# A change to a kernel

A Trainium2 kernel in raw Bass. Each change is traced through the code before it is run; then its result is given, and at the end why.

## The inputs

From the reference program:

~~~python
D_MODEL = 2048
BATCH = 1
SEQ = 512
DEPTH = 2
GRID_W = 64
HEAD_DIM = 128
A_HEADS = 8
A_KV_HEADS = 2
B_HEADS = 4
B_Q_LORA = 512
B_KV_LORA = 256
B_NOPE = 128
B_ROPE = 64
B_V = 128
C_HEADS = 4
WIN_ROWS = 8
WIN_COLS = 16
D_MIX = A_HEADS * HEAD_DIM + B_HEADS * B_V + C_HEADS * HEAD_DIM
Q_BLOCK = 128
ROPE_THETA = 10000.0
NORM_EPS = 1e-6
IN_SPLITS = (
    A_HEADS * HEAD_DIM,
    A_KV_HEADS * HEAD_DIM,
    A_KV_HEADS * HEAD_DIM,
    A_HEADS * HEAD_DIM,
    B_Q_LORA,
    B_KV_LORA,
    B_ROPE,
    B_HEADS * B_V,
    C_HEADS * HEAD_DIM,
    C_HEADS * HEAD_DIM,
    C_HEADS * HEAD_DIM,
    C_HEADS * HEAD_DIM,
)
D_IN = sum(IN_SPLITS)
D_MIX_2 = D_MODEL
EPS = 1e-6
SWA_HEAD_DIM = 64
SWA_HEADS = D_MIX_2 // 2 // SWA_HEAD_DIM
SWA_KV_HEADS = 4
SWA_GROUP = SWA_HEADS // SWA_KV_HEADS
SWA_WIDTH = SWA_HEADS * SWA_HEAD_DIM
SWA_KV_WIDTH = SWA_KV_HEADS * SWA_HEAD_DIM
WINDOW = 128
ROT_DIM = SWA_HEAD_DIM // 4
ROPE_THETA_2 = 500000.0
SG_GROUPS = 8
def setup_inputs(seed=0):
    out = dict(first_inputs(seed))
    for name, value in second_inputs(seed + 1).items():
        if name != "x":
            out[name + "_2"] = value
    return out
def setup_inputs(seed=0):
    import zlib
    import numpy as np
    out = dict(_drawn_inputs(seed))
    spreads = {}
    factors = {'b_mod_2': 4.894,
     'g_post_2': 4.7,
     'swa_sinks_2': 37.338,
     'sg_b_2': 4.845,
     'sg_ln_g_2': 8.0,
     'sg_ln_b_2': 47.18,
     'gla_b_gate_2': 6.691,
     'gla_norm_g_2': 5.774}
    for name, (base, spread) in spreads.items():
        noise = np.random.default_rng([zlib.crc32(name.encode()), seed]).standard_normal(out[name].shape)
        drawn = base * np.exp(spread * noise) if base else spread * noise
        out[name] = __import__('jax').numpy.asarray(drawn.astype(out[name].dtype))
    for name, factor in factors.items():
        out[name] = (out[name] * factor).astype(out[name].dtype)
    return out
~~~

## The kernel

This version passes the check below. Parts that the changes do not touch are left out, as marked.

~~~python
from contextlib import ExitStack
import numpy as np
import concourse.bass as bass
from concourse import mybir
F32 = mybir.dt.float32
F32R = mybir.dt.float32r
I32 = mybir.dt.int32
ALU = mybir.AluOpType
ACT = mybir.ActivationFunctionType
AX = mybir.AxisListType
P = 128
SEQ = 512
TT = SEQ // P
DM = 2048
KC = DM // P
# ... lines 16 to 19 left out
NIN, NIN2 = 12, 11
# ... lines 21 to 24 left out
A_H, A_KV, B_H, C_H = 8, 2, 4, 4
B_Q, B_KV, B_NOPE, B_ROPE, B_V = 512, 256, 128, 64, 128
GRID_W = 64
# ... lines 28 to 33 left out
Y_B, Y_C = 1024, 1536
# ... lines 35 to 49 left out
    def __init__(self, sem, per, credit=0):
        self.sem, self.per, self.credit = sem, per, credit
        self.made = 0
    def at(self, blk, l, n):
        return l * self.per[blk] + (self.credit + n + (2 * self.per[0] if blk else 0))
# ... lines 55 to 59 left out
def tables():
    t = np.arange(SEQ)
    row, col = t // GRID_W, t % GRID_W
# ... lines 63 to 102 left out
def build(nc, io, only_first=False):
    with ExitStack() as ctx:
# ... lines 105 to 109 left out
        def sb(name, shape, dt=F32, at=None):
            size = int(np.prod(shape[1:])) * 4
            offset = place[0] if at is None else at
            t = nc.alloc_sbuf_tensor_at(name, shape, dt, offset=offset, align_bytes=4)
            if at is None:
                sb_at[name] = offset
                place[0] += size
                assert place[0] <= base + arena_bytes, (name, place[0] - base)
            return t
        ht_at = place[0]
        act_hi = sb("act_hi", [P, KC, SEQ], F32R)
        act_lo = sb("act_lo", [P, KC, SEQ], F32R)
        late = sb("late", [P, 2 * KC * SEQ], at=ht_at)
# ... lines 123 to 126 left out
        zone_at = place[0]
# ... lines 128 to 136 left out
        cols = sb("cols", [P, 96])
# ... lines 138 to 158 left out
        bnst = sb("bnst", [P, TT, 6], at=wmod_at + 2208)
        mv = sb("mv", [P, TT, 2], at=wmod_at + 2304)
        sums_s = sb("sums_s", [P, 4, 2], at=wmod_at + 2400)
        cgw = sb("cgw", [P, KC, G_RANK], at=wmod_at + 2432)
        cgw_hl = sb("cgw_hl", [P, KC, 2, G_RANK], F32R, at=wmod_at + 8 * PW)
        la_hi = sb("la_hi", [P, TT, 256], F32R, at=wmod_at + 12 * PW)
        assert sb_at["macc"] == wmod_at + 16 * PW
# ... lines 166 to 171 stand in the diff
            v = of[:, first:first + size]
            if len(shape) == 1:
                return v
            return v.rearrange(f"p ({' '.join(names)}) -> p {' '.join(names)}",
                               **{n: s for n, s in zip(names, shape)})
        xs = view(0, TT, DM)
        probs = view(PP, 4, SEQ)
        probsT = view(PP + 2048, 4, SEQ)
        tanh_tmp = view(ZT, 2, PW)
        tanh_c = view(PP + 1024, 2, PW)
        rpb_pad = view(ZV, RPB_P)
        bank = [ctx.enter_context(nc.psum_tensor(f"bank{i}", [P, 512], F32)) for i in range(8)]
# ... lines 184 to 191 left out
        CQ_BANK, CKV_BANK = [bank[4], bank[5], bank[6], bank[4]], [bank[5], bank[7]]
# ... lines 193 to 200 left out
        def count(name, per1, per2=None, credit=0):
            return Count(sem(name), (per1, per1 if per2 is None else per2), credit)
# ... lines 203 to 215 left out
        lin_free = [count(f"lin_free{t}", NP, NP2, credit=1) for t in range(TT)]
        xp_done = count("xp_done", 2 * KC)
        xp_hi = count("xp_hi", 2 * KC)
        xp_free = count("xp_free", 2 * KC, credit=4)
        J1, J2 = 40, 29
        job_done = count("job_done", J1, J2)
        job_ev = count("job_ev", J1, J2, credit=2)
        b_hi = count("b_hi", 1 + 3 * B_H, 0)
        cq_turned = count("cq_turned", 4, 0)
# ... lines 225 to 230 stand in the diff
        turn_done = count("turn_done", UNITS, PAIRS, credit=4)
        pt_done = count("pt_done", UNITS, PAIRS, credit=2)
        pv_done = count("pv_done", UNITS, PAIRS, credit=4)
        fin_done = count("fin_done", UNITS, PAIRS, credit=2)
        sq_new = count("sq_new", TT, TT)
        sq_done = count("sq_done", TT * NOUT, TT * NOUT, credit=1)
        tanh_done = count("tanh_done", 16, 16)
        prep = count("prep", 12, 22, credit=2 * TT)
        XR_READY, A_READY, BTM_READY, QPE_READY = 0, 1, 2, 3
# ... lines 240 to 242 left out
        b_in = count("b_in", 16 * 3, 0)
# ... lines 244 to 280 left out
        mod_landed = [count(f"mod_landed{s}", 16 * NIN * KC // 4, 0) for s in range(2)]
        mod_used = count("mod_used", NIN * KC, 0, credit=4)
        mod_sum = count("mod_sum", NIN, 0, credit=1)
        mod_ev = count("mod_ev", NIN, 0, credit=1)
        mod_row = count("mod_row", 16 * NIN, 0, credit=1)
        dve_link = count("dve_link", DVE_LINKS1, DVE_LINKS2)
        aside = {}
        def apart(eng):
            if eng not in aside:
                aside[eng] = sem(f"aside{len(aside)}")
            eng.sem_inc(aside[eng], 1)
        block = ctx.enter_context(nc.Block())
        qT_c, kT_c, v_c = view(ZT, C_H, SEQ), view(ZK, C_H, SEQ), view(ZV, TT, PW)
        g_c = view(ZQ, C_H, GM, GRID_W)
        q_a, kv_a = view(ZQ, TT, A_H * HD), view(ZV, TT, 2 * A_KV * HD)
        qT_a, kT_a = view(ZT, 4, SEQ), view(ZK, A_KV, SEQ)
        cq_b, ckv_b = view(ZQ, TT, B_Q), view(ZV, TT, B_CKV_W)
# ... lines 298 to 304 stand in the diff
        knT_lo = act_hi[:, 0:4, :]
        qnT_hi, qnT_lo = act_hi[:, 6:10, :], act_hi[:, 10:14, :]
        kpT_hi, kpT_lo = act_hi[:, 14, :], act_hi[0:B_ROPE, 15, :]
        knT_hi = act_lo[:, 0:4, :]
        qpT_hl = act_lo[:, 4:8, :]
        qpe = view(12288, TT, B_H * B_ROPE, of=late)
        qpe_two = view(13312, TT, B_H, 2, B_ROPE, of=late)
        late_tmp = view(15360, 2, 2, 256, of=late)
        v_b, kpe_two = view(ZQ, TT, SEQ), view(ZQ + 2048, TT, 2, B_ROPE)
# ... lines 314 to 317 left out
        def tok(t):
            return slice(t * P, (t + 1) * P)
        def scores_c(h, t):
            return [(qT_c[:, h, tok(t)], kT_c[:, h, :])]
# ... lines 322 to 340 left out
        BR_B = dict(name="B", turn=TURN, begun=0, first=48, heads=B_H, scores=scores_b, v=lambda h, kt: v_b[:, kt, h * HD:(h + 1) * HD],
                    y=Y_B, j0=19)
        def turn_job(srcs, width, dst, scale=1.0):
            return ("turn", srcs, width, dst, scale)
        def mm_job(groups, n, dst, scale=1.0):
            return ("mm", groups, n, dst, scale)
        JOBS_C = [turn_job([view(PP + 2048, TT, PW)[:, t, h * HD:(h + 1) * HD] for t in range(TT)], P, kT_c[:, h, :])
                  for h in range(C_H)] + \
                 [turn_job([view(PP, TT, PW)[:, t, h * HD:(h + 1) * HD] for t in range(TT)], P, qT_c[:, h, :], -SC_C)
                  for h in range(C_H)]
        JOBS_AK = [turn_job([kv_a[:, t, h * HD:(h + 1) * HD] for t in range(TT)], P, kT_a[:, h, :]) for h in range(A_KV)]
# ... lines 352 to 366 stand in the diff
        B_KP = BR_B["j0"] + TT
        B_QN, B_KN, B_VQ = B_KP + 1, B_KP + 1 + B_H, B_KP + 1 + 2 * B_H
        assert 1 + len(JOBS_C + JOBS_AK + JOBS_AQ + JOBS_B1 + JOBS_B2 + JOBS_B3) == J1
        q_s, kv_s = view(ZQ, TT, S_H * S_D), view(ZV, TT, 2 * S_KV * S_D)
        def by_pairs(ap):
            return ap.rearrange("p (r g d) -> p g r d", r=4, g=2)
        def keys_of(n):
            return [n] if n == 0 else [n - 1, n]
        qT_p, kT_p = view(ZT, 4, SEQ), view(ZK, 2, SEQ)
        probs_p, probsT_p = view(PP, 3, 2, 2 * P + 4), view(PP + 2048, 4, SEQ)
# ... lines 377 to 417 left out
        def _(sp):
# ... lines 419 to 424 left out
            def in_panel(l, p, col, width=PW):
                for j in range(ND):
                    double(0, l, p, j, io["w_in"], col, width)
# ... lines 428 to 433 left out
            with sp.Fori(0, 2) as l:
# ... lines 435 to 456 left out
                for n, name in enumerate(("a_q_norm", "a_k_norm")):
                    src = io[name][bass.ds(l, 1), :]
                    sp.dma_start(view(PP + 2560 + n * HD, HD), src.broadcast_to([P, HD])).then_inc(a_in.sem, 16)
# ... lines 460 to 464 left out
                sp.dma_start(view(PP, 4, 768), io["b_w_uq"][bass.ds(l, 1)].rearrange("o (k p) n -> p (o k) n", p=P))\
                  .then_inc(b_in.sem, 16)
                sp.dma_start(view(ZK, 2, 1024), io["b_w_ukv"][bass.ds(l, 1)].rearrange("o (k p) n -> p (o k) n", p=P))\
                  .then_inc(b_in.sem, 16)
                sp.dma_start(view(PP + 3072, 2 * TT * B_ROPE), io["rope_b"].rearrange("p a t d -> p (a t d)"))\
                  .then_inc(b_in.sem, 16)
# ... lines 471 to 495 left out
            with sp.Fori(0, 2) as l:
# ... lines 497 to 533 left out
                sp.dma_start(view(ZT + 1024, (LEVELS + 1) * CHUNK + P), io["gla_masks"]).then_inc(gla_in.sem, 16)
# ... lines 535 to 552 left out
        def _(pe):
            def panel(blk, l, p, width=PW, src=None, n0=0, row=None, between=None, finished=0, opened=None, tail=False):
                if src is not None:
                    for k in range(4):
                        turns(blk, l, n0, k, src)
                steps = [(j, range(TT)) for j in range(ND)]
                if tail:
                    steps = steps[:ND - RH] + [(j, ts) for ts in (range(0, 2), range(2, TT)) for j in range(ND - RH, ND)]
                for j, ts in steps:
                    pe.wait_ge(lo_done.sem, lo_done.at(blk, l, p * ND + j + 1))
                    for a in range(2):
                        k = 2 * j + a
                        hi_w, lo_w = whi[:, j % RH, a, 0:width], wlo[:, j % RH, a, 0:width]
                        if src is not None:
                            pe.wait_ge(xp_free.sem, xp_free.at(blk, l, n0 + k + 1))
                        for t in ts:
                            if k == 0:
                                pe.wait_ge(lin_free[t].sem, lin_free[t].at(blk, l, p))
                                if opened:
                                    opened(t)
                            out = LIN[t][:, 0:width]
                            hi_x, lo_x = act_hi[:, k, tok(t)], act_lo[:, k, tok(t)]
                            pe.matmul(out, hi_x, lo_w, start=(k == 0), stop=False)
                            pe.matmul(out, hi_x, hi_w, start=False, stop=False)
                            mm = pe.matmul(out, lo_x, hi_w, start=False, stop=(k == KC - 1))
                            if k == KC - 1:
                                mm.then_inc(lin_done.sem, 1)
                        if a == 1 and j < ND - 1 and ts[-1] == TT - 1:
                            mm.then_inc(w_used.sem, 1)
                        if src is not None and k + 4 < KC:
                            turns(blk, l, n0, k + 4, src)
                    if ts[-1] < TT - 1:
                        continue
                    if j == 0 and row is not None:
                        mod_row_sum(l, row, finished)
                    if between:
                        between(j)
            def turns(blk, l, n0, k, src):
                if src is Y and blk == 1 and k == Y_C // P:
                    pe.wait_ge(prep.sem, prep.at(1, l, Y_READY + 1))
                if blk == 0 and n0 == KC and k == 2:
                    pe.wait_ge(fin_done.sem, fin_done.at(0, l, UNITS))
                if blk == 0 and n0 == 0 and k % (KC // 2) == 0:
                    pe.wait_ge(prep.sem, prep.at(0, l, -2 if k == 0 else 0))
                if src is xs and k in (0, 4, 8):
                    pe.wait_ge(prep.sem, prep.at(blk, l, XS_READY + (k // 4 + 1) * TT))
# ... lines 599 to 604 left out
            def job(blk, l, n, jb):
                kind, parts, width, dst, scale = jb
# ... lines 607 to 619 left out
            def score(blk, l, br, i):
                u = br["first"] + i
                pe.wait_ge(exp_done.sem, exp_done.at(blk, l, u + 1 - 2))
                parts = br["scores"](i // 4, i % 4)
# ... lines 624 to 663 left out
            def banks_free(l, panels, blk=0):
                for t in range(TT):
                    pe.wait_ge(lin_free[t].sem, lin_free[t].at(blk, l, panels))
# ... lines 667 to 675 left out
            with pe.Fori(0, 2) as l:
                pe.wait_ge(small_in.sem, small_in.at(0, l, 48))
                pe.wait_ge(lin_free[0].sem, lin_free[0].at(0, l, 0))
# ... lines 679 to 696 left out
                def opened_c(i):
                    if i in (2, 3):
                        pe.wait_ge(lin_free[i - 2].sem, lin_free[i - 2].at(0, l, 4))
# ... lines 700 to 707 left out
                def begin_a(j):
                    if j == 4:
                        pe.wait_ge(prep.sem, prep.at(0, l, A_READY + 1))
# ... lines 711 to 721 left out
                def opened_a(i):
                    if i in (2, 3):
                        pe.wait_ge(lin_free[i - 2].sem, lin_free[i - 2].at(0, l, 9))
                    if i == 3:
                        pe.wait_ge(mod_ev.sem, mod_ev.at(0, l, 7))
                        for t in (2, 3):
                            pe.wait_ge(lin_free[t].sem, lin_free[t].at(0, l, 9))
# ... lines 729 to 742 left out
                def begin_b(j):
                    if j == 6:
                        pe.wait_ge(prep.sem, prep.at(0, l, BTM_READY + 1))
                        for r in range(3):
                            apart(pe)
                            latent_turn(cq_b, CQ_BANK[r], r, cq_turned)
# ... lines 749 to 756 left out
                pe.wait_ge(b_in.sem, b_in.at(0, l, 48))
                apart(pe)
                def rotated_part(t, parts):
# ... lines 760 to 762 left out
                    if 3 in parts:
                        mm.then_inc(job_done.sem, 1)
                for t in range(2):
                    b = (n + t) % 2
                    pe.wait_ge(lin_free[b].sem, lin_free[b].at(0, l, NIN))
# ... lines 768 to 773 left out
                for t in range(2, TT):
                    job(0, l, n + t, JOBS_B2[t])
                job(0, l, B_KP, JOBS_B1[0])
                banks_free(l, NIN)
                n = B_QN
                for jb in JOBS_B2[TT:TT + B_H]:
                    job(0, l, n, jb)
# ... lines 781 to 786 stand in the diff
                pe.wait_ge(prep.sem, prep.at(0, l, QPE_READY + 1))
                apart(pe)
                for h in range(B_H):
                    job(0, l, n, JOBS_B2[TT + 2 * B_H + h])
                    job(0, l, n + 1, JOBS_B3[h])
                    n += 2
                def turned_b(h):
# ... lines 794 to 800 left out
                panel(0, l, NIN, src=Y, n0=KC)
                apart(pe)
                with pe.Fori(NIN + 1, NP - 1) as p:
                    panel(0, l, p, row=p - 4)
# ... lines 805 to 842 left out
            def swa(l):
                for i in range(BEGUN, PAIRS + 3):
# ... lines 845 to 850 left out
                    if i < 4:
                        for t in ((0,), (1, 2, 3))[i - 2]:
                            pe.wait_ge(lin_free[t].sem, lin_free[t].at(1, l, 7))
# ... lines 854 to 936 left out
            def state_values(l, t):
                pe.wait_ge(gv_done.sem, gv_done.at(1, l, t + 1))
                pe.wait_ge(prep.sem, prep.at(1, l, QC_READY + t // 2 + 1))
# ... lines 940 to 970 left out
            def spatial(l, j):
# ... lines 972 to 978 left out
                if j in (5, 6):
                    if j == 5:
                        pe.wait_ge(prep.sem, prep.at(1, l, SG_READY + 1))
# ... lines 982 to 989 left out
            def gla(l):
                pe.wait_ge(job_ev.sem, job_ev.at(1, l, J_QK))
                pe.wait_ge(gsum_round.sem, gsum_round.at(1, l, 1))
                pe.wait_ge(prep.sem, prep.at(1, l, LA_READY + 1))
# ... lines 994 to 1015 left out
            with pe.Fori(0, 2) as l:
                pe.wait_ge(small_in.sem, small_in.at(1, l, 96))
                pe.wait_ge(lin_free[0].sem, lin_free[0].at(1, l, 0))
# ... lines 1019 to 1024 left out
                def begin_p(j):
                    if j == 0:
                        pe.wait_ge(prep.sem, prep.at(1, l, S_READY + 1))
# ... lines 1028 to 1057 left out
        def _(act):
# ... lines 1059 to 1064 left out
            def panel(blk, l, p, take, width=PW, after=True, next_width=PW, between=None, turned=None, row=None, begin=None):
                if turned:
                    for k in range(2 * LEAD):
                        turned(k)
                for j in range(LEAD, ND):
                    split_hi(blk, l, p, j, width)
                    if turned:
                        turned(2 * j)
                        turned(2 * j + 1)
                    if between:
                        between(j)
                if after:
                    for j in range(LEAD):
                        split_hi(blk, l, p + 1, j, next_width)
                if begin:
                    begin()
                if row is not None:
                    mod_row_out(l, row)
                if take:
                    take(l, p)
            def take_copy(dst, width=PW, blk=0):
                def go(l, p):
                    if blk == 0:
                        act.wait_ge(prep.sem, prep.at(0, l, XR_READY + 1))
                    for t in (0, 2):
                        act.wait_ge(lin_done.sem, lin_done.at(blk, l, p * TT + t + 1))
                        act.activation(dst(t, p), LIN[t][:, 0:width], ACT.Copy,
                                       scale=1.0 if blk else xr[:, 0, t:t + 1]).then_inc(lin_free[t].sem, 1)
                return go
            def take_queries(panel_of):
                def go(l, p):
                    for t in (0, 2):
                        act.wait_ge(lin_done.sem, lin_done.at(1, l, p * TT + t + 1))
                        act.activation(by_pairs(q_s[:, t, panel_of * PW:(panel_of + 1) * PW]),
                                       LIN[t][:, :].rearrange("p (g r d) -> p g r d", g=2, r=4), ACT.Copy)\
                           .then_inc(lin_free[t].sem, 1)
                return go
            def take_tanh(blk=0, tmp=tanh_tmp):
                def go(l, p):
                    for t in range(TT):
                        act.wait_ge(lin_done.sem, lin_done.at(blk, l, p * TT + t + 1))
                        if t >= 2:
                            act.wait_ge(lin_free[t - 2].sem, lin_free[t - 2].at(blk, l, p + 1))
                        act.activation(tmp[:, t % 2, :], LIN[t][:, :], ACT.Tanh,
                                       scale=0.5 if blk else xr[:, 1, t:t + 1])\
                           .then_inc(tanh_done.sem, 1)
                return go
            def mod_row_out(l, p):
                act.wait_ge(mod_sum.sem, mod_sum.at(0, l, p + 1))
                act.wait_ge(mod_row.sem, mod_row.at(0, l, 16 * p))
                act.activation(mrow[:, :], MSUM[0:1, :], ACT.Copy).then_inc(mod_ev.sem, 1)
                act.wait_ge(mod_ev.sem, mod_ev.at(0, l, p + 1))
                act.dma_start(mod_dram[bass.ds(l, 1), bass.ds(p * PW, PW)], mrow[:, :]).then_inc(mod_row.sem, 16)
            def in_panel(l, p, take, **kw):
                panel(0, l, p, take, **kw)
# ... lines 1120 to 1124 left out
            def new_squares(l, ts):
                for t in ts:
                    act.wait_ge(prep.sem, prep.at(1, l, tile_new(l, t)))
# ... lines 1128 to 1140 left out
            def turned_hi(blk, l, n0, scale):
                def go(k):
                    act.wait_ge(xp_done.sem, xp_done.at(blk, l, n0 + k + 1))
                    s = scale if isinstance(scale, float) else scale[:, k:k + 1]
                    act.activation(act_hi[:, k, :], XP[k % 4][:, :], ACT.Copy, scale=s).then_inc(xp_hi.sem, 1)
                return go
            def turned_then_saved(l):
                high = turned_hi(0, l, 0, cols)
                def go(k):
                    high(k)
                    t = (k - 7) // 2
                    if k % 2 == 1 and 0 <= t < TT:
# ... lines 1153 to 1155 left out
                        act.wait_ge(prep.sem, prep.at(0, l, t + 1 - TT))
                        act.dma_start(x_dram[:, t, :], Y[:, t, :]).then_inc(x_saved.sem, 16)
                return go
            def squares_between(l):
                def go(j):
# ... lines 1161 to 1164 left out
                    if 0 <= t < TT:
                        act.wait_ge(prep.sem, prep.at(0, l, t + 1 - TT))
# ... lines 1167 to 1170 left out
            def turned_mod(l):
                def go(k):
                    act.wait_ge(xp_done.sem, xp_done.at(1, l, k + 1))
                    act.wait_ge(xp_free.sem, xp_free.at(1, l, k + 1 - 2))
                    act.activation(turn_tmp[:, k % 2, :], XP[k % 4][:, :], ACT.Identity, scale=cols[:, k:k + 1],
                                   bias=cols[:, KC + k:KC + k + 1]).then_inc(xp_hi.sem, 1)
# ... lines 1177 to 1189 left out
            def take_turn(blk, l, br, i):
# ... lines 1191 to 1194 left out
                act.activation(probsT[:, u % 4, 0:w], br["turn"][u % 2][:, 0:w], ACT.Copy).then_inc(pt_done.sem, 1)
# ... lines 1196 to 1202 left out
            def job_high(l, n, dst, scale=1.0):
                act.wait_ge(job_done.sem, job_done.at(0, l, n + 1))
                act.activation(dst, job_bank(n)[:, :], ACT.Copy, scale=scale).then_inc(b_hi.sem, 1)
# ... lines 1206 to 1214 left out
            def pair_turned(l, i):
# ... lines 1216 to 1218 left out
                act.activation(probsT_p[:, i % 4, 0:w], PAIR_TURN[:, 0:w], ACT.Copy).then_inc(pt_done.sem, 1)
# ... lines 1220 to 1244 left out
            act.activation(ctmp[:, :], JOB[0][:, 0:KC], ACT.Tanh, scale=0.5).then_inc(boot_act, 1)
            for l in range(2):
# ... lines 1247 to 1250 left out
                in_panel(l, 0, take_copy(lambda t, p: view(0, TT, PW)[:, t, :]), turned=turned_then_saved(l),
                         between=squares_between(l))
                in_panel(l, 1, take_copy(lambda t, p: view(2048, TT, PW)[:, t, :]), row=0)
                in_panel(l, 2, take_copy(lambda t, p: v_c[:, t, :]), row=1)
                in_panel(l, 3, take_tanh(tmp=tanh_c), row=2, begin=begun(BR_C, l))
                attention(0, l, BR_C)
                with act.Fori(4, 6) as p:
                    in_panel(l, p, take_copy(lambda t, p: zone[:, bass.ds(ZQ + t * 1024 + (p - 4) * PW, PW)]), row=p - 1)
                in_panel(l, 6, take_copy(lambda t, p: kv_a[:, t, :]), row=5)
                in_panel(l, 7, take_tanh(), row=6)
                in_panel(l, 8, take_tanh(), begin=begun(BR_A, l))
                attention(0, l, BR_A)
                in_panel(l, 9, take_copy(lambda t, p: cq_b[:, t, :]), next_width=B_CKV_W)
                in_panel(l, 10, take_copy(lambda t, p: ckv_b[:, t, :], B_CKV_W), width=B_CKV_W, row=7)
                def latent_out(parts):
                    for r in parts:
# ... lines 1267 to 1275 stand in the diff
                for h in range(B_H):
                    job_high(l, B_KN + h, knT_hi[:, h, :])
                for h in range(B_H):
                    job_high(l, B_VQ + 2 * h + 1, qpT_hl[:, h, :])
                attention(0, l, BR_B)
                out_panel(0, l, NIN, True, turned=turned_hi(0, l, KC, 0.5))
                out_panel(0, l, NIN + 1, True, row=9)
                out_panel(0, l, NIN + 2, True, row=10)
                last_panel(0, l, NIN - 1, (0, 1) if l == 0 else (1, 0))
# ... lines 1285 to 1292 left out
            def gelu_between(l):
                def go(j):
# ... lines 1295 to 1299 left out
                    if j == 2:
                        for t in range(TT):
                            act.wait_ge(lin_free[t].sem, lin_free[t].at(1, l, 9))
# ... lines 1303 to 1305 left out
                    else:
                        act.activation(gelu_tmp, gelu_tmp, ACT.Tanh, scale=GELU_B).then_inc(gelu_act.sem, 1)
# ... lines 1308 to 1320 left out
            def log_decays_high(l):
                act.wait_ge(la_made.sem, la_made.at(1, l, 1))
                act.activation(la_hi[:, :, :].rearrange("p t n -> p (t n)"), lg, ACT.Copy).then_inc(la_high.sem, 1)
            def sums_rounded(l):
                def go(j):
                    if j == 3:
                        act.wait_ge(gla_in.sem, gla_in.at(1, l, 32))
                        act.activation(gsum[:, :, :], gsum_raw, ACT.Copy).then_inc(gsum_round.sem, 1)
                return go
            def rank_high(l):
                def go(j):
                    if j == 3:
                        act.wait_ge(cg_in.sem, cg_in.at(1, l, 16))
                        act.activation(cgw_hl[:, :, 0, :], cgw[:, :, :], ACT.Copy).then_inc(cg_hi.sem, 1)
# ... lines 1335 to 1352 left out
            for l in range(2):
                act.wait_ge(prep.sem, prep.at(1, l, XS_READY + 1))
# ... lines 1355 to 1386 left out
            for t in range(TT):
                act.wait_ge(prep.sem, prep.at(1, 2, t + 1 - TT))
                act.dma_start(x_dram[:, t, :], Y[:, t, :]).then_inc(x_saved.sem, 16)
        @block.vector
        def _(dve):
            def split_lo(blk, l, p, j, width=PW):
# ... lines 1393 to 1396 left out
                dve.tensor_tensor(wlo[:, j % RH, :, 0:width], stage[:, j % RS, :, 0:width],
                                  whi[:, j % RH, :, 0:width].bitcast(F32), ALU.subtract).then_inc(lo_done.sem, 1)
# ... lines 1399 to 1412 left out
            def panel(blk, l, p, take, width=PW, after=True, next_width=PW, between=None, turned=None, mod=None, begin=None):
                if turned:
                    for k in range(2 * LEAD):
                        turned(k)
                for j in range(LEAD, ND):
                    split_lo(blk, l, p, j, width)
                    if turned:
                        turned(2 * j)
                        turned(2 * j + 1)
                    if between:
                        between(j)
                    if mod is not None:
                        mod_pair(l, mod, j - LEAD)
                for j in range(LEAD):
                    if after:
                        split_lo(blk, l, p + 1, j, next_width)
                    if mod is not None and (j < LEAD - 1 or begin):
                        mod_pair(l, mod, ND - LEAD + j)
                if begin:
                    begin()
                if take:
                    take(l, p)
                if mod is not None and not begin:
                    mod_pair(l, mod, ND - 1)
            def take_copy(dst, width=PW, blk=0):
                def go(l, p):
                    for t in (1, 3):
                        dve.wait_ge(lin_done.sem, lin_done.at(blk, l, p * TT + t + 1))
                        if blk:
                            dve.tensor_copy(dst(t, p), LIN[t][:, 0:width]).then_inc(lin_free[t].sem, 1)
                        else:
                            dve.tensor_scalar(dst(t, p), LIN[t][:, 0:width], xr[:, 0, t:t + 1], None, ALU.mult)\
                               .then_inc(lin_free[t].sem, 1)
                return go
            def take_queries(panel_of):
                def go(l, p):
                    for t in (1, 3):
                        dve.wait_ge(lin_done.sem, lin_done.at(1, l, p * TT + t + 1))
                        dve.tensor_copy(by_pairs(q_s[:, t, panel_of * PW:(panel_of + 1) * PW]),
                                        LIN[t][:, :].rearrange("p (g r d) -> p g r d", g=2, r=4)).then_inc(lin_free[t].sem, 1)
                return go
            def take_gate(ycol, n, blk=0, tmp=tanh_tmp):
                def go(l, p):
                    for t in range(TT):
                        dve.wait_ge(tanh_done.sem, tanh_done.at(blk, l, n(p) * TT + t + 1))
                        dve.scalar_tensor_tensor(out=Y[:, t, bass.ds(ycol(p), PW)], in0=tmp[:, t % 2, :], scalar=1.0,
                                                 in1=LIN[t][:, :], op0=ALU.add, op1=ALU.mult)\
                           .then_inc(lin_free[t].sem, 1)
                return go
# ... lines 1462 to 1478 left out
            def normalise(piece, ts=range(TT)):
                for t in ts:
                    c = PIECES[piece]
                    dve.tensor_scalar(xs[:, t, c], Y[:, t, c], rs[:, NEW + t:NEW + t + 1], None, ALU.mult).then_inc(prep.sem, 1)
# ... lines 1483 to 1494 left out
            def turned_mod(l):
                def go(k):
                    dve.wait_ge(xp_hi.sem, xp_hi.at(1, l, k + 1))
                    dve.tensor_copy(act_hi[:, k, :], turn_tmp[:, k % 2, :]).then_inc(dve_link.next(), 1)
# ... lines 1499 to 1506 left out
            def take_job(blk, l, n, jb):
                kind, parts, width, dst, scale = jb
# ... lines 1509 to 1515 left out
                else:
                    dve.tensor_scalar(dst, src, scale, None, ALU.mult).then_inc(job_ev.sem, 1)
            def job_low(l, n, m, dst, high, rows, scale=1.0):
                dve.wait_ge(b_hi.sem, b_hi.at(0, l, m + 1))
                src = job_bank(n)[rows, :]
                if scale == 1.0:
                    dve.tensor_tensor(dst, src, high.bitcast(F32), ALU.subtract).then_inc(job_ev.sem, 1)
                else:
                    dve.scalar_tensor_tensor(out=dst, in0=src, scalar=scale, in1=high.bitcast(F32), op0=ALU.mult,
                                             op1=ALU.subtract).then_inc(job_ev.sem, 1)
# ... lines 1526 to 1563 left out
            def scaled(blk, l, p, ts):
                for t in ts:
                    dve.wait_ge(sq_done.sem, sq_done.at(blk, l, (p - NINS[blk]) * TT + t + 1))
                    dve.tensor_tensor(Y[:, t, bass.ds((p - NINS[blk]) * PW, PW)], LIN[t][:, :],
                                      zone[:, bass.ds(ZT + (p - NINS[blk]) * PW, PW)], ALU.mult).then_inc(lin_free[t].sem, 1)
            def residual(ts, c):
                for t in ts:
                    dve.scalar_tensor_tensor(out=Y[:, t, c], in0=Y[:, t, c], scalar=rs[:, PAIR_SUM + t:PAIR_SUM + t + 1],
                                             in1=xs[:, t, c], op0=ALU.mult, op1=ALU.add).then_inc(prep.sem, 1)
# ... lines 1573 to 1598 left out
            def root_between(l):
                def go(j):
                    if j == ND - 1:
# ... lines 1602 to 1605 left out
                        dve.tensor_copy(xr[:, 0, :], rs[:, NEW:NEW + TT]).then_inc(prep.sem, 1)
                        dve.wait_ge(prep.sem, prep.at(0, l, XR_READY + 1))
# ... lines 1608 to 1632 left out
            def a_sums(l, t):
                nh = A_H + A_KV
                sq = view(PP, nh, HD)
                if t == 0:
                    for i in range(TT):
                        dve.wait_ge(lin_free[i].sem, lin_free[i].at(0, l, 7))
                q, k = q_a[:, t, :], kv_a[:, t, 0:A_KV * HD]
                dve.wait_ge(dve_link.sem, dve_link.now(0, l))
                dve.tensor_tensor(view(PP, A_H * HD), q, q, ALU.mult).then_inc(dve_link.next(), 1)
                dve.tensor_tensor(view(PP + A_H * HD, A_KV * HD), k, k, ALU.mult).then_inc(dve_link.next(), 1)
                dve.wait_ge(dve_link.sem, dve_link.now(0, l))
                dve.tensor_reduce(ss[:, t * nh:(t + 1) * nh], sq, AX.X, ALU.add).then_inc(dve_link.next(), 1)
            def a_rope(l, t):
# ... lines 1646 to 1656 left out
                for x, n, o in ((q, A_H, 0), (k, A_KV, A_H * HD)):
                    done = rope(0, l, x, view(PP + o, n, HD), view(PP + 1280 + o, n, HD),
                                over(rope_a[:, 0, t, :], n), over(rope_a[:, 1, t, :], n), 32)
                    if t == TT - 1 and n == A_KV:
                        done.then_inc(prep.sem, 1)
# ... lines 1662 to 1680 left out
            def b_between(l):
                junk = view(ZT + 1024, PW)
                def go(j):
                    if j == 2:
                        for t in range(TT):
                            dve.wait_ge(lin_free[t].sem, lin_free[t].at(0, l, 11))
                        for t in range(TT):
                            for x, o in ((cq_b[:, t, :], 0), (ckv_b[:, t, 0:B_KV], TT)):
                                dve.tensor_tensor_reduce(junk[:, 0:x.shape[-1]], x, x, float(B_Q // x.shape[-1]), 0.0,
                                                         ALU.mult, ALU.add, ss[:, o + t:o + t + 1]).then_inc(dve_link.next(), 1)
                                dve.wait_ge(dve_link.sem, dve_link.now(0, l))
                    elif j == 3:
                        rsqrt(0, l, 2 * TT, B_Q)
                    elif j == 4:
                        for t in range(TT):
                            dve.tensor_scalar(cq_b[:, t, :], cq_b[:, t, :], rs[:, t:t + 1], None, ALU.mult).then_inc(dve_link.next(), 1)
                            dve.tensor_scalar(ckv_b[:, t, 0:B_KV], ckv_b[:, t, 0:B_KV], rs[:, TT + t:TT + t + 1], None,
                                              ALU.mult).then_inc(dve_link.next(), 1)
                    elif j == 5:
                        dve.wait_ge(b_in.sem, b_in.at(0, l, 48))
                        dve.wait_ge(dve_link.sem, dve_link.now(0, l))
                        rope(0, l, ckv_b[:, :, B_KV:B_CKV_W], view(PP + 3584, TT, B_ROPE), view(PP + 3840, TT, B_ROPE),
                             cos_b, sin_b, 16, two=kpe_two).then_inc(prep.sem, 1)
                return go
# ... lines 1705 to 1714 left out
            for l in range(2):
                dve_link.made = 0
                dve.wait_ge(job_done.sem, job_done.at(0, l, 1))
                dve.tensor_copy(cols[:, 0:KC + 6], JOB[0][:, 0:KC + 6]).then_inc(job_ev.sem, 1)
# ... lines 1719 to 1721 left out
                def mask_bias(j):
                    if j == 4:
                        dve.wait_ge(g_in.sem, g_in.at(0, l, 32))
                        g = view(ZQ, C_H * GM, GRID_W)
                        dve.scalar_tensor_tensor(out=g, in0=g, scalar=-1.0, in1=over(gmask[:, :], C_H * GM),
                                                 op0=ALU.mult, op1=ALU.subtract).then_inc(dve_link.next(), 1)
# ... lines 1728 to 1745 left out
                panel(0, l, 7, take_gate(lambda p: 0, lambda p: 1), between=a_between1(l))
# ... lines 1747 to 1755 left out
                def begin_a():
                    for i in range(BEGUN):
                        row_max(0, l, BR_A, i)
                def more_a(h):
                    if h + 1 < A_H:
                        take_job(0, l, i0 + 3 + h, JOBS_AQ[h + 1])
                panel(0, l, 8, take_gate(lambda p: PW, lambda p: 2), between=turned_a, begin=begin_a)
# ... lines 1763 to 1769 stand in the diff
                    dve.wait_ge(job_ev.sem, job_ev.at(0, l, BR_B["j0"] + t + 1))
                    x = qpe[:, t, :].rearrange("p (h d) -> p h d", h=B_H)
                    done = rope(0, l, x, late_tmp[:, t % 2, 0, :].rearrange("p (h d) -> p h d", h=B_H),
                                late_tmp[:, t % 2, 1, :].rearrange("p (h d) -> p h d", h=B_H),
                                over(cos_b[:, t, :], B_H), over(sin_b[:, t, :], B_H), 16, two=qpe_two[:, t, :, :, :])
                    if t == TT - 1:
                        done.then_inc(prep.sem, 1)
                    else:
                        done.then_inc(dve_link.next(), 1)
# ... lines 1779 to 1789 stand in the diff
                    job_low(l, B_QN + t, 1 + t, qnT_lo[:, t, :], qnT_hi[:, t, :], every, SC_B)
                for h in range(B_H):
                    job_low(l, B_KN + h, 1 + B_H + h, knT_lo[:, h, :], knT_hi[:, h, :], every)
                for h in range(B_H):
                    take_job(0, l, B_VQ + 2 * h, JOBS_B2[TT + 2 * B_H + h])
                    low = slice(B_ROPE, P)
                    job_low(l, B_VQ + 2 * h + 1, 1 + 2 * B_H + h, qpT_hl[low, h, :], qpT_hl[low, h, :], low)
# ... lines 1797 to 1800 left out
                out_panel(0, l, NIN, True, gain_landed, turned=turned_lo(0, l, KC, 0.5), mod=9)
                with dve.Fori(NIN + 1, NP - 1) as p:
# ... lines 1803 to 1805 left out
            def angles(l):
# ... lines 1807 to 1809 left out
                def go(j):
# ... lines 1811 to 1822 left out
                    dve.tensor_scalar(turns, turns, 1.5 * 2 ** 23, None, ALU.subtract).then_inc(dve_link.next(), 1)
# ... lines 1824 to 1875 left out
            def swa_rope(l):
                for t in range(TT):
                    dve.wait_ge(lin_free[t].sem, lin_free[t].at(1, l, 3))
# ... lines 1879 to 1882 left out
                for x, n, o in ((q_s, S_H, 0), (kv_s[:, :, 0:S_KV * S_D], S_KV, 2048)):
# ... lines 1884 to 1892 left out
                    dve.tensor_tensor(x1, t1, t2, ALU.subtract).then_inc(dve_link.next(), 1)
# ... lines 1894 to 1896 left out
                dve.tensor_tensor(x2, t3, t4, ALU.add).then_inc(prep.sem, 1)
            def gelu_between(l):
                def go(j):
# ... lines 1900 to 1904 left out
                    if j == 2:
                        dve.wait_ge(soft_act.sem, soft_act.at(1, l, 2))
                        dve.scalar_tensor_tensor(out=lg, in0=lg, scalar=0.0, in1=soft,
                                                 op0=ALU.min, op1=ALU.subtract).then_inc(la_made.sem, 1)
# ... lines 1909 to 1911 left out
                    if j == 2:
                        for t in range(TT):
                            dve.wait_ge(lin_free[t].sem, lin_free[t].at(1, l, 9))
# ... lines 1915 to 1923 left out
            def norm_between(l):
                def go(j):
# ... lines 1926 to 1933 left out
                    if j == 2:
                        dve.wait_ge(la_high.sem, la_high.at(1, l, 1))
                        dve.wait_ge(dve_link.sem, dve_link.now(1, l))
                        dve.tensor_tensor(la_lo[:, :, :].rearrange("p t n -> p (t n)"), lg,
                                          la_hi[:, :, :].rearrange("p t n -> p (t n)").bitcast(F32), ALU.subtract)\
                           .then_inc(prep.sem, 1)
# ... lines 1940 to 1952 left out
                    elif j in (3, 4):
                        for t in (2 * j - 6, 2 * j - 5):
                            dve.tensor_scalar(v_g[:, t, :], v_g[:, t, :], mv[:, t, 0:1], rs[:, t:t + 1],
                                              ALU.subtract, ALU.mult).then_inc(dve_link.next(), 1)
# ... lines 1957 to 1960 left out
                            if t == TT - 1:
                                done.then_inc(prep.sem, 1)
# ... lines 1963 to 1973 left out
            def spatial(l, n):
# ... lines 1975 to 1987 left out
                for i in range(2):
                    g = 2 * n + i
                    y = Y[:, :, Y_B + g * SG_C:Y_B + (g + 1) * SG_C]
                    dve.tensor_tensor(y, y, view(PP + (n % 2) * PW + i * 256, TT, SG_C), ALU.mult).then_inc(dve_link.next(), 1)
# ... lines 1992 to 2013 left out
            def gla(l):
# ... lines 2015 to 2060 left out
                def decayed_queries(pr):
                    dve.wait_ge(sum_exp.sem, sum_exp.at(1, l, sums_for(pr, LEVELS)))
                    dve.tensor_tensor(qcT[:, pr, :, :, :].rearrange("p h t n -> p (h t n)"),
                                      ez[:, pr, LEVELS, :, :, :].rearrange("p h t n -> p (h t n)"),
                                      qkT[:, 0, pr, :, :, :].rearrange("p h t n -> p (h t n)"), ALU.mult).then_inc(prep.sem, 1)
# ... lines 2066 to 2102 left out
            def gla_gated(l, ts):
                for n in range(ts[0] * G_H, (ts[-1] + 1) * G_H):
# ... lines 2105 to 2110 left out
                    else:
                        ins.then_inc(prep.sem, 1)
            for l in range(2):
                dve_link.made = 0
                dve.wait_ge(job_done.sem, job_done.at(1, l, 1))
                dve.tensor_copy(cols[:, 0:88], JOB[0][:, 0:88]).then_inc(job_ev.sem, 1)
                dve.wait_ge(job_ev.sem, job_ev.at(1, l, 1))
                dve.tensor_tensor(cols[:, 32:48], cols[:, 32:48], cols[:, 64:80], ALU.add).then_inc(dve_link.next(), 1)
                dve.tensor_tensor(cols[:, 16:32], cols[:, 16:32], cols[:, 48:64], ALU.add).then_inc(dve_link.next(), 1)
                dve.tensor_scalar(bias_c[:, :], cols[:, 80:88], 0.5, None, ALU.mult).then_inc(dve_link.next(), 1)
# ... lines 2121 to 2148 left out
                for t in range(TT):
                    dve.wait_ge(lin_free[t].sem, lin_free[t].at(1, l, NIN2))
                gla(l)
                def gains(j):
# ... lines 2153 to 2156 left out
                    if j == ND - 1:
# ... lines 2158 to 2161 left out
                        dve.tensor_tensor(g, g, view(ZK, DM), ALU.mult).then_inc(dve_link.next(), 1)
# ... lines 2163 to 2226 left out
~~~

## The check

Each version is built for the chip and then run in the instruction-level simulator with its race detector on. The run must end, and the outputs must be finite and agree with the reference within bounds. A version can fail by a data race, a semaphore race, a deadlock, NaN or inf, wrong values, a read of memory that it has not written, or a refusal by the build. The simulator fills memory that was never written with NaN and refuses most reads of bytes that still belong to an earlier tile. The race detector takes semaphore waits and drains, with what follows from them, as order. Queue order serves between TensorE's matmuls and transposes, except in the row-tile case below; on another engine it does not order a compute instruction's write after an earlier compute instruction's read, whatever the distance. It also counts as data races, when nothing orders them, two engines on one PSUM bank and 32-partition quadrant, reads included; two matmuls from different row tiles of one tiling mode into one bank and quadrant; and two Pool instructions in which different Q7 cores both read or both write the same 16 partitions, the cores being counted from each operand's start partition. A wait on an engine's compute instruction covers its earlier compute instructions. Most reads of SBUF or PSUM bytes last written under another tensor's name are refused, padding included.

## Change 1, to the kernel above

~~~diff
--- before.py
+++ after.py
@@ -166,6 +166,11 @@
         PP, ZQ, ZT, ZK, ZV = 0, 4096, 8192, 10240, 12288
         la_lo = sb("la_lo", [P, TT, 256], F32R, at=zone_at + 4 * (PP + 3072))
         gsum = sb("gsum", [P, LEVELS + 2, P], F32R, at=zone_at + 4 * ZT)
+        ukv_lo = sb("ukv_lo", [P, 2, 4, 2, P], F32R, at=zone_at + 4 * ZK)
+        ukv_hi0 = sb("ukv_hi0", [P, 4, 2, P], F32R, at=zone_at + 4 * (ZQ + 2560))
+        ukv_hi1v = sb("ukv_hi1v", [P, 4, P], F32R, at=zone_at + 4 * (ZQ + 3584))
+        ukv_hi1k = sb("ukv_hi1k", [P, 4, P], F32R, at=zone_at + 4 * (PP + 3584))
+        ckvT_lo = sb("ckvT_lo", [P, 2, SEQ], F32R, at=zone_at + 4 * ZT)
         def view(first, *shape, of=zone):
             size = int(np.prod(shape))
             names = "abcd"[:len(shape)]
@@ -225,6 +230,9 @@
         cq_out = count("cq_out", 4, 0)
         ckv_turned = count("ckv_turned", 2, 0)
         ckv_out = count("ckv_out", 2, 0)
+        ckv_hi = count("ckv_hi", 2, 0)
+        ukv_high = count("ukv_high", 3, 0)
+        ukv_low = count("ukv_low", 3, 0)
         score_done = count("score_done", UNITS, PAIRS)
         max_done = count("max_done", UNITS, 2 * PAIRS)
         exp_done = count("exp_done", UNITS, PAIRS, credit=2)
@@ -298,7 +306,7 @@
         wuq, wukv = view(PP, 4, 768), view(ZK, 2, 1024)
         cos_b = view(PP + 3072, TT, B_ROPE)
         sin_b = view(PP + 3072 + TT * B_ROPE, TT, B_ROPE)
-        cqT_last, ckvT = view(1024, 2, SEQ, of=late), view(2048, 2, SEQ, of=late)
+        cqT_last, ckvT_hi = view(1024, 2, SEQ, of=late), act_hi[:, 4:6, :]
         cqT_first = view(ZT + 1024, 2, SEQ)
         def cqT(r):
             return cqT_first[:, r, :] if r < 2 else cqT_last[:, r - 2, :]
@@ -352,15 +360,29 @@
         JOBS_AQ = [turn_job([q_a[:, t, h * HD:(h + 1) * HD] for t in range(TT)], P, qT_a[:, (h + 2) % 4, :]) for h in range(A_H)]
         B_QC, B_KC = KC, KC + 4
         wuq_h = wuq.rearrange("p k (h e) -> p k h e", h=B_H)
-        wukv_h = wukv.rearrange("p k (h e) -> p k h e", h=B_H)
+        wukv_h = wukv.rearrange("p k (h w e) -> p k h w e", h=B_H, w=2)
+        def ukv_hi(r, w):
+            return ukv_hi0[:, :, w, :] if r == 0 else (ukv_hi1k, ukv_hi1v)[w][:, :, :]
+        def keys_up(h):
+            parts = []
+            for r in range(2):
+                hi, lo = ukv_hi(r, 0)[:, h, :], ukv_lo[:, r, h, 0, :]
+                parts += [(lo, ckvT_hi[:, r, :]), (hi, ckvT_lo[:, r, :]), (hi, ckvT_hi[:, r, :])]
+            return parts
+        def values_up(t):
+            parts = []
+            for r in range(2):
+                hi, lo = ukv_hi(r, 1), ukv_lo[:, r, :, 1, :]
+                parts += [(ckvT_hi[:, r, tok(t)], lo), (ckvT_lo[:, r, tok(t)], hi), (ckvT_hi[:, r, tok(t)], hi)]
+            return parts
         JOBS_B1 = [turn_job([kpe_two[:, t, :, :].rearrange("p a d -> p (a d)") for t in range(TT)], P, None)]
         JOBS_B2 = [mm_job([(cqT(r)[:, tok(t)], wuq_h[:, r, :, B_NOPE:]) for r in range(4)], B_H * B_ROPE,
                           qpe[:, t, :], SC_B) for t in range(TT)] + \
                   [mm_job([(wuq_h[:, r, h, 0:B_NOPE], cqT(r)) for r in range(4)], SEQ, None, SC_B)
                    for h in range(B_H)] + \
-                  [mm_job([(wukv_h[:, r, h, 0:B_NOPE], ckvT[:, r, :]) for r in range(2)], SEQ, None)
+                  [mm_job(keys_up(h), SEQ, None)
                    for h in range(B_H)] + \
-                  [mm_job([(ckvT[:, r, tok(t)], wukv_h[:, r, :, B_NOPE:]) for r in range(2)], SEQ, v_b[:, t, :])
+                  [mm_job(values_up(t), SEQ, v_b[:, t, :])
                    for t in range(TT)]
         JOBS_B3 = [turn_job([qpe_two[:, t, h, :, :].rearrange("p a d -> p (a d)") for t in range(TT)], P, None)
                    for h in range(B_H)]
@@ -781,6 +803,8 @@
                     n += 1
                 pe.wait_ge(ckv_out.sem, ckv_out.at(0, l, 2))
                 apart(pe)
+                pe.wait_ge(ukv_low.sem, ukv_low.at(0, l, 3))
+                apart(pe)
                 for jb in JOBS_B2[TT + B_H:TT + 2 * B_H]:
                     job(0, l, n, jb)
                     n += 1
@@ -1267,9 +1291,20 @@
                         act.wait_ge(cq_turned.sem, cq_turned.at(0, l, r + 1))
                         act.activation(cqT(r), CQ_BANK[r][:, :], ACT.Copy, scale=cols[:, B_QC + r:B_QC + r + 1])\
                            .then_inc(cq_out.sem, 1)
-                in_panel(l, 11, take_tanh(), row=8, begin=lambda: latent_out(range(2)))
+                def begin_b():
+                    latent_out(range(2))
+                    act.wait_ge(b_in.sem, b_in.at(0, l, 48))
+                    act.wait_ge(prep.sem, prep.at(0, l, BTM_READY + 1))
+                    act.activation(ukv_hi0[:, :, :, :], wukv_h[:, 0, :, :, :], ACT.Copy).then_inc(ukv_high.sem, 1)
+                    for w in range(2):
+                        act.activation(ukv_hi(1, w), wukv_h[:, 1, :, w, :], ACT.Copy).then_inc(ukv_high.sem, 1)
+                in_panel(l, 11, take_tanh(), row=8, begin=begin_b)
                 act.wait_ge(lin_done.sem, lin_done.at(0, l, 12 * TT))
                 latent_out(range(2, 4))
+                for r in range(2):
+                    act.wait_ge(ckv_turned.sem, ckv_turned.at(0, l, r + 1))
+                    act.activation(ckvT_hi[:, r, :], CKV_BANK[r][:, :], ACT.Copy, scale=cols[:, B_KC + r:B_KC + r + 1])\
+                       .then_inc(ckv_hi.sem, 1)
                 job_high(l, B_KP, kpT_hi)
                 for h in range(B_H):
                     job_high(l, B_QN + h, qnT_hi[:, h, :], SC_B)
@@ -1763,7 +1798,15 @@
                 attention(0, l, BR_A, more_a)
                 panel(0, l, 9, take_copy(lambda t, p: cq_b[:, t, :]), next_width=B_CKV_W, mod=7)
                 panel(0, l, 10, take_copy(lambda t, p: ckv_b[:, t, :], B_CKV_W), width=B_CKV_W, mod=8)
-                panel(0, l, 11, take_gate(lambda p: Y_B, lambda p: 3), between=b_between(l))
+                def begin_b():
+                    dve.wait_ge(ukv_high.sem, ukv_high.at(0, l, 1))
+                    dve.tensor_tensor(ukv_lo[:, 0, :, :, :], wukv_h[:, 0, :, :, :], ukv_hi0[:, :, :, :].bitcast(F32), ALU.subtract)\
+                       .then_inc(ukv_low.sem, 1)
+                    for w in range(2):
+                        dve.wait_ge(ukv_high.sem, ukv_high.at(0, l, w + 2))
+                        dve.tensor_tensor(ukv_lo[:, 1, :, w, :], wukv_h[:, 1, :, w, :], ukv_hi(1, w).bitcast(F32), ALU.subtract)\
+                           .then_inc(ukv_low.sem, 1)
+                panel(0, l, 11, take_gate(lambda p: Y_B, lambda p: 3), between=b_between(l), begin=begin_b)
                 n = BR_B["j0"]
                 every = slice(0, P)
                 def rotated(t):
@@ -1779,11 +1822,15 @@
                         dve.wait_ge(dve_link.sem, dve_link.now(0, l))
                 dve.wait_ge(lin_done.sem, lin_done.at(0, l, NIN * TT))
                 for t in range(TT):
+                    dve.wait_ge(lin_free[t].sem, lin_free[t].at(0, l, NIN))
+                for t in range(TT):
                     take_job(0, l, n + t, JOBS_B2[t])
                     if t in (1, 2):
-                        dve.wait_ge(ckv_turned.sem, ckv_turned.at(0, l, t))
-                        dve.tensor_scalar(ckvT[:, t - 1, :], CKV_BANK[t - 1][:, :], cols[:, B_KC + t - 1:B_KC + t], None,
-                                          ALU.mult).then_inc(ckv_out.sem, 1)
+                        dve.wait_ge(ckv_hi.sem, ckv_hi.at(0, l, t))
+                        dve.scalar_tensor_tensor(out=ckvT_lo[:, t - 1, :], in0=CKV_BANK[t - 1][:, :],
+                                                 scalar=cols[:, B_KC + t - 1:B_KC + t],
+                                                 in1=ckvT_hi[:, t - 1, :].bitcast(F32), op0=ALU.mult, op1=ALU.subtract)\
+                           .then_inc(ckv_out.sem, 1)
                 job_low(l, B_KP, 0, kpT_lo, kpT_hi[0:B_ROPE, :], slice(0, B_ROPE))
                 for t in range(TT):
                     rotated(t)
~~~

### Trace

**1.** Hunks in order.
- New names over zone bytes: `ukv_lo` at ZK (2048 words), `ukv_hi0` at ZQ+2560 (1024), `ukv_hi1v` at ZQ+3584 (512), `ukv_hi1k` at PP+3584 (512), `ckvT_lo` at ZT (1024).
- New semaphores: `ckv_hi` (2 per layer), `ukv_high` (3), `ukv_low` (3).
- `ckvT` in `late` becomes `ckvT_hi = act_hi[:, 4:6, :]`.
- `wukv_h` gains an axis; `keys_up` and `values_up` give six matmuls per job.
- PE waits `ukv_low` before the key jobs.
- ACT: `begin_b` rounds the weights; later it copies both ckv banks.
- DVE: `begin_b` subtracts; four `lin_free` waits; the ckv evacuation becomes a subtraction.

**2.** Does any new name cover live bytes? In zone words, `wuq` is 0..3071, `cos_b` and `sin_b` are 3072..3583, and `ukv_hi1k` is 3584..4095. ZQ holds `cq_b`/`v_b` in 4096..6143 and `kpe_two` in 6144..6655; `ukv_hi0` is 6656..7679 and `ukv_hi1v` 7680..8191. ZT: `ckvT_lo` is 8192..9215 and `cqT_first` 9216..10239. ZK: `ukv_lo` is 10240..12287, exactly `wukv`. `ckv_b` is at ZV. The static map overlaps in three places of interest: the rope temporaries at PP+3584 and PP+3840, `tanh_tmp` at ZT, and `wukv` itself.

**3.** Rope temporaries: DVE writes them at `j == 5` and its last rope instruction increments `prep` to BTM_READY+1. ACT runs `act.wait_ge(prep.sem, prep.at(0, l, BTM_READY + 1))` before writing `ukv_hi1k`. A wait on one DVE instruction covers the earlier ones, so the write is ordered. The same edge covers old `q_a` bytes at ZQ+2560: the DVE reads precede it, and the PE turns of `q_a` precede the `job_done` values consumed during attention A. Old `probsT` slot 3 at PP+3584 was already overwritten by DVE's rope, hence its order reaches ACT too.

**4.** Weight halves. `wukv_h[:, 0, :, :, :]` is [128,4,2,128], equal to `ukv_hi0`. `wukv_h[:, 1, :, w, :]` is [128,4,128], equal to `ukv_hi1k` (w=0) or `ukv_hi1v` (w=1). ACT waits b_in 48 for l=0 and 96 for l=1, all three loads. ACT increments `ukv_high` to 1, 2, 3. DVE waits 1 before overwriting r=0 in place, then 2 for r=1,w=0 and 3 for r=1,w=1. The second layer uses 4, 5, 6. Input and output indices are identical: `ukv_lo[r,h,w,e]` is word r·1024+h·256+w·128+e, the same as `wukv`. An elementwise in-place subtraction reads what it replaces at the same place, with no shifted overlap.

**5.** Could DVE writing r=1,w=0 collide with ACT still reading r=1,w=1? The runs alternate by 128 words: word 1024+h·256 to +127 against +128 to +255. No byte is shared. The name change also applies only to the w=0 runs, so the w=1 read still finds `zone` bytes written by the DMA. Byte-exact tracking is what the check describes.

**6.** Is there a cycle in the begin callbacks? ACT needs `cq_turned` 1 and 2, issued by PE at `j == 6` of panel 11, which needs BTM_READY and lo_done for earlier j. DVE gives BTM_READY at j=5 in its main loop. DVE has issued all its splits for panel 11 and the first LEAD of panel 12 before `begin()`. ACT's next-panel `split_hi` also precede its begin. DVE then waits on ACT, whose begin waits only on PE, SP and that earlier prep. After it ACT does `mod_row_out` and `take_tanh`; DVE gates afterwards. No back edge appears.

**7.** `ckvT_hi`: `late` starts at `ht_at`, like `act_hi`; chunks 4 and 5 are words 2048..3071, the bytes of the old `ckvT`. `knT_lo` takes chunks 0..3 and `qnT_hi` starts at 6. PE reads of panel 11 end before `act.wait_ge(lin_done.sem, lin_done.at(0, l, 12 * TT))`, which precedes the ACT write. Closed, and reads and writes now share the name `act_hi`.

**8.** Banks: `CKV_BANK` is bank 5 and bank 7. ACT reads after `ckv_turned` r+1 and increments `ckv_hi`; DVE reads after `ckv_hi.at(0, l, t)` with t=1, 2. Thus ACT and DVE never read one of these banks together. PE reuse behind `ckv_out` 2 now follows both readers. For t=1 DVE evacuates r=0 while ACT may read r=1, a different bank.

**9.** Does the new ACT wait on `ckv_turned` 2 block anything? ACT releases `ckv_hi` 1 before waiting for it. `cq_out` 3 and 4 are already issued. If PE places its second ckv turn behind q jobs, DVE can still evacuate t=0, 1 and, given `ckv_hi` 1, job 2. The lines issuing the ckv turns are left out; the old DVE code needed turn 2 after job t=2, so nothing later than that can gate it. `job_high(B_KP)` follows and its PE job is issued after these.

**10.** `ckvT_lo` over `tanh_tmp`: readers are the panel 11 gates on DVE, writers ACT's tanh. The new loop waits `lin_free[t].at(0, l, NIN)`, i.e. 1+12 for l=0, reached when the panel 11 gate of each t has completed. ACT's tanh writes precede `tanh_done`, which those gates waited for. This makes a wait where DVE queue order would not serve.

**11.** PE inputs. `ckv_out` 2 carries `ckvT_lo` and, through `ckv_hi`, `ckvT_hi`. `ukv_low` 3 carries `ukv_lo` and, through `ukv_high` 3, all high halves. Value jobs follow in queue order. Every operand is F32R written by an ACT or DVE instruction. Keys: lhsT [128,128], rhs [128,512]; values: lhsT [128,128], rhs [128,4,128]: 512 columns, one bank. Terms lo·hi + hi·lo + hi·hi for both r give the product less lo·lo, as the panels do. How `job` sets start/stop is left out; multi-part lists of four and two already passed through it.

**12.** DVE operands: `scalar_tensor_tensor` takes one PSUM tensor (the Trainium skill's PSUM page allows at most one), one SBUF tensor at partition 0 and a [P,1] scalar. It computes c·s − hi, and hi is ACT's scaled copy with the same column B_KC+r. Legal and consistent.

**13.** Later users: B attention's `probsT` slot 3 covers `ukv_hi1k`; ACT writes it after a `turn_done`, and the PE turn stands behind the key jobs. `v_b` does not reach ZQ+2560. `xs` covers words 0..8191, so PP and ZQ get the zone name again once rewritten. The SP lines that load the output gain into ZT are left out. `ckvT_lo` is read until the value jobs, later than `cqT_first`, so a gain load gated only on the query jobs would race; the printed lines do not show this gate.

**14.** Weighing: no printed line yields a fault. The riskiest new access is `ckvT_lo` over `tanh_tmp`, closed by the `lin_free[t].at(0, l, NIN)` waits; next is the in-place `ukv_lo`, closed by the `ukv_high` waits. The residue is the unseen gain load into ZT and the semaphore and job lines left out. The forecast is that the version passes.

Verdict before the run: it passes the check (chance of passing: 80 in 100).

### Result

The version passed the check.

## Why change 1 passed

A near version failed with a data race:

~~~text
RaceCondition: Single-core race (core 0)
WRITE(ckvT_lo_98) without proper synchronization with prior op READ(zone_56) which is DVE instruction #677, but this WRITE is only synchronized with DVE instructions through #676.
Prior Instruction I-16200 : DVE TensorScalarPtr wait:S[tanh_done]>=15 out=[dt.float32@Y_52_set+5120:[[8192, 128], [1, 512]]] in=[dt.float32@zone_56_set+8192:[[14336, 128], [1, 512]], 1, dt.float32@bank2_set:[[512, 128], [1, 512]]] op0=AluOpType.add reverse0=False op1=AluOpType.mult reverse1=False apply_transpose=False is_tensor_scalar_addr=False is_scalar_tensor_tensor=True is_tensor_tensor_scan=False negate_second_output=False  update:S[lin_free2]++1
[cut]
~~~

From that version to this one:

~~~diff
--- before.py
+++ after.py
@@ -1823,4 +1823,6 @@
                 dve.wait_ge(lin_done.sem, lin_done.at(0, l, NIN * TT))
                 for t in range(TT):
+                    dve.wait_ge(lin_free[t].sem, lin_free[t].at(0, l, NIN))
+                for t in range(TT):
                     take_job(0, l, n + t, JOBS_B2[t])
                     if t in (1, 2):
~~~

The easiest place to break was `ckvT_lo`, placed at ZT. Its 1024 words, 8192..9215, are exactly `tanh_tmp`. The last readers there are the four panel 11 gates on DVE, and the new writer is DVE as well. By the stated rule of the check, DVE queue order does not put a write after an earlier read. The added `dve.wait_ge(lin_free[t].sem, lin_free[t].at(0, l, NIN))` does, because each gate increments `lin_free[t]`; the target is 1 + 12 = 13 in the first layer.

The near version lacks only those waits. Its message names the pair: a write of `ckvT_lo_98` against the read `zone_56_set+8192` in instruction #677. `Y_52_set+5120` is 2·2048 + 1024, `bank2` is the operand and `tanh_done` is 15, so this is the gate of t=2, reading slot 0.

Synchronization reached only #676. Likely this is the gate of t=1, known through ACT: for t=3 it waits `lin_free[t - 2]` before its tanh, and the DVE write waits `ckv_hi` from ACT. Nothing there covers the gates of t=2 and t=3. In the kernel before the change the ckv result went to `late`, away from ZT, so this pair did not exist.

On a chip. No chip run of this version is shown, and a pass in the simulator leaves that open.

The trace in hindsight. The forecast was right. Step 10 decided it: it saw that `ckvT_lo` lies over `tanh_tmp`, that the gates read it, and that the `lin_free` waits order the write "where DVE queue order would not serve". Its 1+12 recounts to 13. Step 13 left the gain load into ZT open; the pass settles that for the simulator, though the line stays unseen. Steps 9 and 11 rested partly on left-out lines: where PE issues the ckv turns, and how `job` sets start and stop. The pass shows no fault from either in the simulator.

To carry over. To carry over is this: when a change gives a scratch region a new name and a DVE write, find the last reads of the old bytes by earlier DVE instructions and require a wait that reaches the last of them, or an explicit drain behind it, since a wait on an engine's compute instruction covers its earlier ones; a wait that arrives through another engine may cover only the earlier of them.
